# A change to a kernel

A Trainium2 kernel in raw Bass. Each change is traced through the code before it is run; then its result is given, and at the end why.

## The inputs

From the reference program:

~~~python
D_MODEL = 1024
BATCH = 1
SEQ = 256
DEPTH = 1
ROPE_THETA = 10000.0
NORM_EPS = 1e-6
Q_BLOCK = 128
MLA_HEADS = 8
MLA_NOPE_DIM = 64
MLA_ROPE_DIM = 32
MLA_QK_DIM = MLA_NOPE_DIM + MLA_ROPE_DIM
MLA_V_DIM = 64
MLA_Q_LORA = 768
MLA_KV_LORA = 256
MLA_WIDTH = MLA_HEADS * MLA_V_DIM
DIFF_HEADS = 4
DIFF_HEAD_DIM = 64
DIFF_V_DIM = 2 * DIFF_HEAD_DIM
DIFF_WIDTH = DIFF_HEADS * DIFF_V_DIM
N_BRANCHES = 2
IN_WIDTH = MLA_Q_LORA + MLA_KV_LORA + MLA_ROPE_DIM + 3 * DIFF_WIDTH + N_BRANCHES * D_MODEL
N_EXPERTS = 32
TOP_K = 4
D_EXPERT = D_MODEL
SWIGLU_ALPHA = 1.702
SWIGLU_LIMIT = 7.0
kernel_name = 'hybrid_mla_diffattn_gated_moe'
~~~

The reference program's inputs, by name, type and shape:

~~~text
x: float32 [1, 256, 1024]
attn_norm: float32 [1, 1024]
w_in: float32 [1, 1024, 4640]
mla_q_lat_norm: float32 [1, 768]
mla_kv_lat_norm: float32 [1, 256]
mla_w_uq: float32 [1, 768, 768]
mla_w_ukv: float32 [1, 256, 1024]
mla_q_norm: float32 [1, 96]
mla_k_norm: float32 [1, 96]
diff_q_norm: float32 [1, 64]
diff_k_norm: float32 [1, 64]
diff_lambda_q1: float32 [1, 64]
diff_lambda_k1: float32 [1, 64]
diff_lambda_q2: float32 [1, 64]
diff_lambda_k2: float32 [1, 64]
diff_subln: float32 [1, 128]
w_branch_mla: float32 [1, 512, 1024]
w_branch_diff: float32 [1, 512, 1024]
w_out: float32 [1, 1024, 1024]
ffn_norm: float32 [1, 1024]
w_router: float32 [1, 1024, 32]
b_router: float32 [1, 32]
w_mlp1: float32 [1, 32, 1024, 2048]
b_mlp1: float32 [1, 32, 2048]
w_mlp2: float32 [1, 32, 1024, 1024]
b_mlp2: float32 [1, 32, 1024]
~~~

## The kernel

This version passes the check below. Parts that the changes do not touch are left out, as marked.

~~~python
import math
from contextlib import ExitStack
import numpy as np
import concourse.bass as bass
from concourse import mybir
F32 = mybir.dt.float32
I32 = mybir.dt.int32
ALU = mybir.AluOpType
ACT = mybir.ActivationFunctionType
AX = mybir.AxisListType
P = 128
SEQ, D = 256, 1024
NM = SEQ // P
KD = D // P
EPS = 1e-6
HA, NOPE, ROPE_A, VA = 8, 64, 32, 64
QK_A = NOPE + ROPE_A
Q_LORA, KV_LORA = 768, 256
KQ, KKV = Q_LORA // P, KV_LORA // P
HD, DD = 4, 64
SUB, DV = 2 * HD, 2 * DD
WA, WD = HA * VA, HD * DV
LAMBDA_INIT = 0.8 - 0.6 * math.exp(-0.3 * 0)
E, TOP_K, F = 32, 4, D
ALPHA, LIMIT = 1.702, 7.0
SLOTS = 64
ROUNDS = SEQ // SLOTS
PAIRS = E // 2
JOBS = ROUNDS * PAIRS
COLS = ROUNDS * E + 2
O_Q, O_KV = 0, Q_LORA
O_DQ = Q_LORA + KV_LORA + ROPE_A
O_DK, O_DV, O_GATE = O_DQ + WD, O_DQ + 2 * WD, O_DQ + 3 * WD
# ... lines 34 to 40 stand in the diff
    out = []
    for c0, n in ((O_Q, Q_LORA // 2), (O_Q + Q_LORA // 2, Q_LORA // 2), (O_KV, KVW), (O_DQ, WD), (O_DK, WD)):
        out += [("w_in", k, KD // 2, c0, n) for k in (0, KD // 2)]
    out += [("w_uq", k, 2, 0, HA * QK_A) for k in range(0, KQ, 2)]
    out += [("w_ukv", 0, KKV, 0, HA * (NOPE + VA))]
    out += [("w_in", k, KD // 2, O_DV, WD) for k in (0, KD // 2)]
    for g in range(2 * D // HALF):
        out += [("w_in", k, KD // 2, O_GATE + g * HALF, HALF) for k in (0, KD // 2)]
    out += [("w_bd", 0, WD // P, h * HALF, HALF) for h in range(2)]
    out += [("w_ba", 0, WA // P, h * HALF, HALF) for h in range(2)]
    out += [("w_out", k, KD // 2, h * HALF, HALF) for h in range(2) for k in (0, KD // 2)]
# ... lines 52 to 57 stand in the diff
          lq1, lk1, lq2, lk2, subln, w_bmla, w_bdiff, w_out, ffn_norm, w_router, b_router,
          w1, b1, w2, b2, rope, out):
    ctx = ExitStack()
    with ctx:
        def sb(name, cols, dt=F32, parts=P):
            return ctx.enter_context(nc.sbuf_tensor(name, [parts, cols], dt))
        sems = {}
        def sem(name):
            if name not in sems:
                sems[name] = ctx.enter_context(nc.semaphore(name))
            return sems[name]
        ring = sb("ring", RING * SLOT)
        acc_r = sb("acc_r", NM * D)
# ... lines 71 to 82 stand in the diff
        v3 = lambda t, a: t.rearrange("p (a b) -> p a b", a=a)
        acc = v3(acc_r[:], NM)
        xn = v3(tok_r[:], NM)
# ... lines 86 to 96 stand in the diff
        qkaT = v3(qkT_r[:], 2 * HA)
        squares = qkT_r[:, 0:2 * HA * QK_A]
        o_b = qkd_r[:, 0:NM * WD].rearrange("p (m h d) -> p m h d", m=NM, h=HD)
        g_ffn = qkd_r[:, NM * WD:NM * WD + D]
        o_bT, o_aT = v3(qka_r[:, 0:HD * SEQ], HD), v3(qka_r[:, HD * SEQ:2 * HD * SEQ], HD)
        merged, mergedT = xn, xnT
        t_sb, tT = xn, xnT
        soft = v3(soft_r[:], 6)
        scored, probs, probsT = soft[:, 0:2], soft[:, 2:4], soft[:, 4:6]
        b1_sb, b2_sb = qkT_r[0:E, 0:2 * F], qkT_r[0:E, 2 * F:2 * F + D]
# ... lines 107 to 110 left out
        pick = qkT_r[0:E, hot_0 + 3 * NM * P:hot_0 + 3 * NM * P + P].rearrange("p (e s) -> p e s", e=2)
        xT = v3(feat_r[:, 0:KD * P], KD)
        glu, sig, lin, act_out = (v3(gate_r[:, i * D:(i + 1) * D], 2) for i in range(4))
        aT = [v3(soft_r[:, i * HALF:(i + 1) * HALF], 4) for i in range(2)]
        y_sb = soft_r[:, D:2 * D]
        fold = sb("fold", E)
        partial = sb("partial", SEQ)
        w_rt = sb("w_rt", KD * E)
# ... lines 119 to 121 left out
        b_rt = sb("b_rt", E)
        ident, before, ones = sb("ident", P), sb("before", P), sb("ones", P)
        mask = sb("mask", 3 * P)
        iota = sb("iota", SLOTS)
        eye32 = sb("eye32", COLS, parts=E)
        place, weight = sb("place", NM * COLS), sb("weight", NM * COLS)
        place_v, weight_v = v3(place[:], NM), v3(weight[:], NM)
# ... lines 129 to 131 left out
        nmax, sums, rsum = (sb(n, 2 * (SUB + HA)) for n in ("nmax", "sums", "rsum"))
        lam = sb("lam", 8)
        logit = sb("logit", NM * (E + 8))
        logit_v = v3(logit[:], NM)
        marked = sb("marked", NM * (E + 8))
        marked_v = v3(marked[:], NM)
        top = sb("top", NM * 8)
        chosen, expd = sb("chosen", NM * E), sb("expd", NM * E)
        chosen_v, expd_v = v3(chosen[:], NM), v3(expd[:], NM)
        negtop, gsum, grec = sb("negtop", NM), sb("gsum", NM), sb("grec", NM)
        weightT = sb("weightT", SEQ, parts=E)
        fullest = sb("fullest", 2)
        fullest_i = sb("fullest_i", 1, I32)
# ... lines 145 to 155 stand in the diff
        def gain(ap, n):
            return ap.rearrange("(a n) -> a n", a=1).broadcast_to([P, n])
        block = ctx.enter_context(nc.Block())
        @block.sync
        def _(sp):
            sp.dma_start(acc[:, 0], x[0:P, :]).then_inc(sem("x_landed0"), 16)
            sp.dma_start(acc[:, 1], x[P:2 * P, :]).then_inc(sem("x_landed1"), 16)
            small = [(tab[:], rope), (g_qkd[:, 0:DD], gain(dq_norm, DD)), (g_qkd[:, DD:2 * DD], gain(dk_norm, DD)),
# ... lines 164 to 166 left out
                     (g_sub[:], gain(subln, DV)), (b_rt[:], gain(b_router, E)),
                     (v3(w_rt[:], KD), w_router.rearrange("(k p) n -> p k n", p=P))]
            assert len(small) == SMALL
            for n, (name, k0, nk, c0, cols) in enumerate(HEAD):
                if n == 4:
                    sp.dma_start(g_qlat, gain(q_lat_norm, Q_LORA)).then_inc(sem("lat_gain_landed"), 16)
                    sp.dma_start(g_kvlat, gain(kv_lat_norm, KV_LORA)).then_inc(sem("lat_gain_landed"), 16)
                if 6 <= n < 6 + SMALL // 2:
                    for dst, src in small[2 * (n - 6):2 * (n - 6) + 2]:
                        sp.dma_start(dst, src).then_inc(sem("small_landed"), 16)
                if n >= RING:
                    sp.wait_ge(ring_used, n - RING + 1)
                src = matrices[name].rearrange("(k p) n -> p k n", p=P)
# ... lines 180 to 192 stand in the diff
                            dst = slot(n).rearrange("p (e g n) -> p e g n", e=2, g=2)[:, a]
# ... lines 194 to 208 stand in the diff
            sp.wait_ge(sem("stored"), 16 * NM)
        @block.gpsimd
        def _(pool):
            pool.memset(ident[:], 0.0).then_inc(sem("const_set"), 1)
            pool.memset(before[:], 1.0).then_inc(sem("const_set"), 1)
            pool.memset(ones[:], 1.0).then_inc(sem("const_set"), 1)
# ... lines 215 to 227 left out
            pool.affine_select(out=eye32[:, 0:ROUNDS * E], in_=eye32[:, 0:ROUNDS * E], compare_op=ALU.not_equal,
                               fill=1.0, base=0, pattern=[[0, ROUNDS], [-1, E]], channel_multiplier=1)\
                .then_inc(sem("tables_ready"), 1)
            for q in range(4):
                pool.affine_select(out=fold[:], in_=fold[:], compare_op=ALU.not_equal, fill=1.0, base=-E * q,
                                   pattern=[[-1, E]], channel_multiplier=1).then_inc(sem("folded"), 1)
                pool.wait_ge(sem("folded"), q + 1)
            pool.iota(iota[:], pattern=[[1, SLOTS]], base=0, channel_multiplier=0,
                      allow_small_or_imprecise_dtypes=True).then_inc(sem("tables_ready"), 1)
        @block.tensor
        def _(pe):
# ... lines 239 to 245 stand in the diff
                    arrive(n)
                    w = head_view(n)
                    for m in range(NM):
                        for k in range(k0, k0 + nk):
                            mm = pe.matmul(banks[m][:, 0:cols], left[:, k, m * P:(m + 1) * P], w[:, k - k0, :],
                                           start=(k == 0), stop=(k == kmax - 1), skip_group_check=True)
                    mm.then_inc(ring_used, 1)
            pe.wait_ge(sem("ident_ready"), 1)
            for m in range(NM):
                pe.wait_ge(sem("xg_ready"), m + 1)
                for k in range(KD):
                    mm = turn(bank[2 * m + k // 4][:, (k % 4) * P:(k % 4 + 1) * P], xn[:, m, k * P:(k + 1) * P])
# ... lines 258 to 264 left out
            def project(u, c0, n):
                i = chunk_index("w_in", 0, c0)
                product(unit(u), xnT, (i, i + 1), n, KD)
            project(0, O_Q, Q_LORA // 2)
            project(1, O_Q + Q_LORA // 2, Q_LORA // 2)
            project(2, O_KV, KVW)
            project(3, O_DQ, WD)
            for m in range(NM):
                b = unit(4 + m)
                pe.wait_ge(sem("lat_ready"), 2 * (m + 1))
                for k in range(KQ + KKV):
                    src = qlat[:, m, k * P:(k + 1) * P] if k < KQ else kvlat[:, m, (k - KQ) * P:(k - KQ + 1) * P]
                    mm = turn(b[k // 4][:, (k % 4) * P:(k % 4 + 1) * P], src)
                mm.then_inc(sem("lat_turned"), 1)
            project(6, O_DK, WD)
            bq = unit(7), unit(8)
            pe.wait_ge(sem("unit_copied"), 2 * 6)
            n0 = chunk_index("w_uq", 0, 0)
            HQ = HA * QK_A // 2
            for i in range(KQ // 2):
# ... lines 285 to 291 left out
                mm.then_inc(ring_used, 1)
# ... lines 293 to 301 left out
            mm.then_inc(ring_used, 1)
# ... lines 303 to 332 left out
            def values(s):
# ... lines 334 to 345 left out
                pe.matmul(b[:, n:2 * n], pT[:, 2 * P:3 * P], v_of(1), start=False, stop=True, skip_group_check=True)\
                  .then_inc(sem("valued"), 1)
            def gate_part(s):
# ... lines 349 to 358 left out
                if q % 2:
                    mm.then_inc(ring_used, 1)
# ... lines 361 to 380 left out
            pe.wait_ge(sem("qkaT_copied"), HA)
# ... lines 382 to 384 left out
            def o_b_turn(m):
# ... lines 386 to 389 left out
                mm.then_inc(sem("o_turned"), 1)
# ... lines 391 to 398 left out
            for m in range(NM):
                for i in range(HD):
                    mm = turn(bank[2 + m][:, i * P:(i + 1) * P],
                              o_a[:, m, 2 * i:2 * i + 2, :].rearrange("p a b -> p (a b)"))
                mm.then_inc(sem("o_turned"), 1)
            product((bank[4], bank[5]), o_bT, (chunk_index("w_bd", 0, HALF),), HALF, 4)
            pe.wait_ge(sem("oT_copied"), 4)
            for h in range(2):
                product((bank[2 * h], bank[2 * h + 1]), o_aT, (chunk_index("w_ba", 0, h * HALF),), HALF, 4)
            def turn_half(src, h, done, ready):
                for m in range(NM):
                    pe.wait_ge(ready, 2 * h + m + 1)
                    for i in range(4):
                        k = 4 * h + i
                        mm = turn(bank[4 + 2 * h + m][:, i * P:(i + 1) * P], src[:, m, k * P:(k + 1) * P])
# ... lines 414 to 416 left out
            for h in range(2):
                n = chunk_index("w_out", 0, h * HALF)
                for i in range(2):
                    if h == 0:
                        pe.wait_ge(sem("mergedT_copied"), 2 * (i + 1))
                    product((bank[2 * h], bank[2 * h + 1]), mergedT, (n + i,), HALF, KD)
# ... lines 423 to 425 left out
            wr = v3(w_rt[:], KD)
            for i in range(2):
                pe.wait_ge(sem("tT_copied"), 2 * (i + 1))
                for q in range(4):
                    k = 4 * i + q
                    mm = pe.matmul(bank[0][q * E:(q + 1) * E, 0:SEQ], wr[:, k, :], tT[:, k, :],
                                   start=(i == 0), stop=(i == 1), skip_group_check=True)
# ... lines 433 to 435 left out
            for m in range(NM):
                mm = pe.matmul(bank[1][:, m * E:(m + 1) * E], partial[:, m * P:(m + 1) * P], fold[:],
                               start=True, stop=True, skip_group_check=True)
            mm.then_inc(sem("logits"), 1)
            pe.wait_ge(sem("chosen"), NM)
            pe.matmul(bank[2][:, 0:E], before[:], chosen_v[:, 0], start=True, stop=True, skip_group_check=True)
# ... lines 442 to 462 stand in the diff
                        mm = pe.matmul(bank[6 + k // 4][:, (k % 4) * P:(k % 4 + 1) * P], t_sb[:, m, k * P:(k + 1) * P],
# ... lines 464 to 489 stand in the diff
                                               w[:, e, g, :], start=False, stop=(k == KD - 1), skip_group_check=True)
                        mm.then_inc(ring_used, 1)
                        if f == 1 and k == 5:
                            pe.wait_ge(sem("act_ready0"), j + 1)
                            turn_act(0)
# ... lines 495 to 501 stand in the diff
                                           aT[k // 4][:, k % 4, e * SLOTS:(e + 1) * SLOTS], w[:, e, h, :],
                                           start=(k == 0), stop=(k == KD - 1), skip_group_check=True)
                    mm.then_inc(ring_used, 1)
                    if k == 2:
                        pe.wait_ge(sem("act_ready1"), j + 1)
                        turn_act(1)
                        pe.wait_ge(sem("gated_ready"), j + 1)
# ... lines 509 to 538 stand in the diff
            act.wait_ge(sem("const_set"), 8)
            for m in range(NM):
                act.wait_ge(sem(f"x_landed{m}"), 16)
                act.activation(qkd_r[:, m * D:(m + 1) * D], acc[:, m], ACT.Square, accum_out=ssq[:, m:m + 1])\
                   .then_inc(sem("x_squared"), 1)
            act.wait_ge(sem("x_squared"), NM)
            act.activation(ssq[:, 0:NM], ssq[:, 0:NM], ACT.Sqrt, bias=eps[:], scale=1.0 / D).then_inc(sem("x_rooted"), 1)
            for i in (1, 3):
                act.wait_ge(sem("xgT_turned"), i + 1)
                act.copy(xnT[:, 4:8, (i // 2) * P:(i // 2 + 1) * P], v3(bank[i][:], 4)).then_inc(sem("xnT_copied"), 1)
            act.wait_ge(sem("x_inverted"), 1)
            def project_copy(u, m, dst, n):
                act.activation(dst, bank[2 * (u % 4) + m][:, 0:n], ACT.Copy, scale=rstd[:, m:m + 1])\
                   .then_inc(sem("unit_copied"), 1)
            act.wait_ge(sem("xgT_turned"), 4)
            for u, c0 in enumerate((O_Q, O_Q + Q_LORA // 2, O_KV)):
                act.wait_ge(ring_used, chunk_index("w_in", 4, c0) + 1)
                for m in range(NM):
                    if u < 2:
                        project_copy(u, m, qlat[:, m, u * Q_LORA // 2:(u + 1) * Q_LORA // 2], Q_LORA // 2)
                    else:
                        project_copy(u, m, kvlat[:, m, :], KVW)
            act.wait_ge(sem("unit_copied"), 6)
            for m in range(NM):
                act.activation(xn[:, m, 0:Q_LORA], qlat[:, m], ACT.Square, accum_out=ssq[:, 4 + m:5 + m])\
                   .then_inc(sem("lat_squared"), 1)
                act.activation(xn[:, m, Q_LORA:], kvlat[:, m, 0:KV_LORA], ACT.Square, accum_out=ssq[:, 6 + m:7 + m])\
                   .then_inc(sem("lat_squared"), 1)
            act.wait_ge(sem("lat_squared"), 4)
            act.activation(ssq[:, 4:6], ssq[:, 4:6], ACT.Sqrt, bias=eps[:], scale=1.0 / Q_LORA).then_inc(sem("lat_rooted"), 1)
            act.activation(ssq[:, 6:8], ssq[:, 6:8], ACT.Sqrt, bias=eps[:], scale=1.0 / KV_LORA).then_inc(sem("lat_rooted"), 1)
            act.wait_ge(ring_used, chunk_index("w_in", 4, O_DQ) + 1)
            for m in range(NM):
                project_copy(3, m, qkd[:, m, 0:SUB, :].rearrange("p a b -> p (a b)"), WD)
            for m in range(NM):
                act.wait_ge(sem("lat_turned"), m + 1)
                for i in range(2):
                    act.copy(latT[:, 4 * i:4 * i + 4, m * P:(m + 1) * P], v3(bank[2 * ((4 + m) % 4) + i][:], 4))\
                       .then_inc(sem("unit_copied"), 1)
            act.wait_ge(ring_used, chunk_index("w_in", 4, O_DK) + 1)
# ... lines 579 to 588 left out
            act.wait_ge(ring_used, chunk_index("w_uq", 4, 0) + 1)
# ... lines 590 to 593 left out
            act.wait_ge(ring_used, chunk_index("w_ukv", 0, 0) + 1)
            for i in range(2):
                for m in range(NM):
                    b = bank[2 * ((9 + i) % 4) + m][:].rearrange("p (h d) -> p h d", h=4)
                    act.copy(qka[:, m, HA + 4 * i:HA + 4 * i + 4, 0:NOPE], b[:, :, 0:NOPE]).then_inc(sem("k_copied"), 1)
                    act.copy(va[:, m, 4 * i:4 * i + 4, :], b[:, :, NOPE:]).then_inc(sem("unit_copied"), 1)
# ... lines 600 to 619 left out
            act.wait_ge(ring_used, chunk_index("w_in", 4, O_DV) + 1)
# ... lines 621 to 630 left out
            def probsT_copy(s):
                act.wait_ge(sem("probs_turned"), s + 1)
                if s >= 2:
                    act.wait_ge(sem("valued"), s - 1)
                act.copy(probsT[:, s % 2], bank[2 + s % 2][:, 0:3 * P]).then_inc(sem("probsT_copied"), 1)
            def gates_copy(s):
                if s % 4 == 3:
                    g = s // 4
                    act.wait_ge(ring_used, chunk_index("w_in", 4, O_GATE + g * HALF) + 1)
# ... lines 640 to 643 left out
            for lo, hi in ((0, SUB), (SUB, SUB + HA)):
                if lo:
                    for i in range(HA):
                        act.wait_ge(sem("qka_turned"), i + 1)
                        act.copy(qkaT[0:QK_A, 2 * i:2 * i + 2, :], v3(bank[i % 6][0:QK_A, :], 2)).then_inc(sem("qkaT_copied"), 1)
                for s in range(lo, hi + 1):
# ... lines 650 to 655 left out
                    if s == SUB + 1:
                        for m in range(NM):
                            act.wait_ge(sem("ob_diffed"), m + 1)
# ... lines 659 to 664 left out
            act.wait_ge(sem("scores"), SUB + HA)
            act.dma_start(b1_sb, b1).then_inc(sem("bias_landed"), 16)
            act.dma_start(b2_sb, b2).then_inc(sem("bias_landed"), 16)
            act.wait_ge(sem("qkd_turned"), NM)
            act.dma_start(g_ffn, gain(ffn_norm, D)).then_inc(sem("ffn_gain_landed"), 16)
            def oT_copy(i):
                act.wait_ge(sem("o_turned"), i + 1)
                dst = o_bT if i < 2 else o_aT
                act.copy(dst[:, :, (i % 2) * P:(i % 2 + 1) * P], v3(bank[i][:], 4)).then_inc(sem("oT_copied"), 1)
# ... lines 674 to 680 left out
            for i in range(4):
                h, m = i // 2, i % 2
                act.wait_ge(sem("merged_turned"), i + 1)
                act.copy(mergedT[:, 4 * h:4 * h + 4, m * P:(m + 1) * P], v3(bank[4 + i][:], 4))\
                   .then_inc(sem("mergedT_copied"), 1)
            for h in range(2):
                for m in range(NM):
                    act.wait_ge(sem("h_ready"), 2 * h + m + 1)
                    act.activation(gate_r[:, (2 * h + m) * HALF:(2 * h + m + 1) * HALF], acc[:, m, h * HALF:(h + 1) * HALF],
                                   ACT.Square, accum_out=ssq[:, 50 + 2 * h + m:51 + 2 * h + m]).then_inc(sem("h_squared"), 1)
            for i in range(4):
                h, m = i // 2, i % 2
                act.wait_ge(sem("t_turned"), i + 1)
                act.copy(tT[:, 4 * h:4 * h + 4, m * P:(m + 1) * P], v3(bank[4 + i][:], 4)).then_inc(sem("tT_copied"), 1)
            act.wait_ge(sem("h_summed"), 1)
            act.activation(ssq[:, 54:56], ssq[:, 54:56], ACT.Sqrt, bias=eps[:], scale=1.0 / D).then_inc(sem("h_rooted"), 1)
            act.wait_ge(sem("partials"), 1)
            act.copy(partial[:], bank[0][:, 0:SEQ]).then_inc(sem("partial_copied"), 1)
            def xT_copy():
                for i in range(2):
                    act.copy(xT[:, 4 * i:4 * i + 4, :], v3(bank[6 + i][:], 4)).then_inc(sem("xT_copied"), 1)
            act.wait_ge(sem("gathered"), 1)
            xT_copy()
# ... lines 704 to 727 stand in the diff
            with act.Fori(1, ROUNDS) as r:
                with act.If(most > r * SLOTS):
                    with act.Fori(0, PAIRS) as p_:
                        pair(r * PAIRS + p_)
        @block.vector
        def _(dve):
            chain = [0]
            def link(ins):
                chain[0] += 1
                ins.then_inc(sem("dve_chain"), 1)
                dve.wait_ge(sem("dve_chain"), chain[0])
            tt, ts, stt = dve.tensor_tensor, dve.tensor_scalar, dve.scalar_tensor_tensor
            dve.memset(logit_v[:, :, E:], -SENTINEL).then_inc(sem("sentinels"), 1)
            dve.wait_ge(sem("gain_landed"), 16)
            for m in range(NM):
                dve.wait_ge(sem(f"x_landed{m}"), 16)
                tt(xn[:, m], acc[:, m], g_attn, ALU.mult).then_inc(sem("xg_ready"), 1)
            for i in (0, 2):
                dve.wait_ge(sem("xgT_turned"), i + 1)
                dve.tensor_copy(xnT[:, 0:4, (i // 2) * P:(i // 2 + 1) * P], v3(bank[i][:], 4)).then_inc(sem("xnT_copied"), 1)
# ... lines 748 to 750 left out
            link(tt(scratch_m[:, 0:2 * DD], lam_in[:, 0:2 * DD], lam_in[:, 2 * DD:], ALU.mult))
            dve.tensor_reduce(lam[:, 0:2], v3(scratch_m[:, 0:2 * DD], 2), AX.X, ALU.add).then_inc(sem("lambda_summed"), 1)
            dve.wait_ge(sem("lat_rooted"), 2)
            dve.wait_ge(sem("lat_gain_landed"), 32)
            link(dve.reciprocal(rstd[:, 4:8], ssq[:, 4:8]))
            for m in range(NM):
                stt(qlat[:, m], qlat[:, m], rstd[:, 4 + m:5 + m], g_qlat, ALU.mult, ALU.mult).then_inc(sem("lat_ready"), 1)
                stt(kvlat[:, m, 0:KV_LORA], kvlat[:, m, 0:KV_LORA], rstd[:, 6 + m:7 + m], g_kvlat, ALU.mult, ALU.mult)\
                    .then_inc(sem("lat_ready"), 1)
            tab_v = tab[:].rearrange("p (m c) -> p m c", m=NM)
            def norm(qk, m, n, width, r):
                t4 = qk[:, m]
                link(tt(t4, t4, r.unsqueeze(2).broadcast_to([P, 2 * n, width]), ALU.mult))
            def scale_gain(qk, m, n, width, gains):
                t4 = qk[:, m]
                for i in range(2):
                    g = gains[:, i * width:(i + 1) * width].unsqueeze(1).broadcast_to([P, n, width])
                    ins = tt(t4[:, i * n:(i + 1) * n], t4[:, i * n:(i + 1) * n], g, ALU.mult)
# ... lines 769 to 772 left out
            def rotate(qk, m, n, width, rot, tab0, tmp, done):
# ... lines 774 to 782 left out
                tt(a, x1, cos, ALU.mult).then_inc(sem("rotated"), 1)
                tt(b, x2, sin, ALU.mult).then_inc(sem("rotated"), 1)
                tt(c, x2, cos, ALU.mult).then_inc(sem("rotated"), 1)
                tt(d, x1, sin, ALU.mult).then_inc(sem("rotated"), 1)
# ... lines 787 to 789 left out
                tt(x2, c, d, ALU.add).then_inc(done, 1)
# ... lines 791 to 807 left out
            def scale_mask(s):
# ... lines 809 to 812 left out
                stt(scored[:, s % 2], bank[s % 2][:, 0:3 * P], scale, mask[:], ALU.mult, ALU.add).then_inc(sem("scored"), 1)
# ... lines 814 to 818 left out
            def head_out(s):
                dve.wait_ge(sem("exped"), 2 * (s + 1))
                link(dve.reciprocal(rsum[:, 2 * s:2 * s + 2], sums[:, 2 * s:2 * s + 2]))
                dve.wait_ge(sem("valued"), s + 1)
                n = DV if s < SUB else VA
                dst = o_raw[:, :, s, :] if s < SUB else o_a[:, :, s - SUB, :]
# ... lines 825 to 827 left out
            for s in range(SUB + 1):
# ... lines 829 to 832 left out
                if s < 6:
# ... lines 834 to 841 left out
                    else:
                        rotate(qka, m, HA, QK_A, ROPE_A, 0, qkT_r, sem("qka_ready"))
# ... lines 844 to 848 left out
            def diff_piece(s):
                if s == SUB:
                    dve.wait_ge(sem("headed"), SUB)
                    dve.wait_ge(sem("qkd_turned"), NM)
                    for m in range(NM):
                        stt(o_b[:, m], pairs[:, m, :, 1], lam[:, 5:6], pairs[:, m, :, 0], ALU.mult, ALU.add)\
                            .then_inc(sem("ob_diffed"), 1)
                elif s == SUB + 2:
                    for m in range(NM):
                        dve.wait_ge(sem("ob_squared"), m + 1)
                        dve.tensor_reduce(ssq[:, 40 + HD * m:40 + HD * (m + 1)], v3(tok_r[:, m * WD:(m + 1) * WD], HD),
                                          AX.X, ALU.add).then_inc(sem("ob_summed"), 1)
# ... lines 861 to 875 left out
            def gate(name, h, g0, b0):
                dve.wait_ge(ring_used, chunk_index(name, 0, h * HALF) + 1)
                for m in range(NM):
                    g = gates[:, m, g0 + h * HALF:g0 + (h + 1) * HALF]
                    tt(g, bank[b0 + m][:], g, ALU.mult).then_inc(sem("branch_gated"), 1)
# ... lines 881 to 892 left out
            for h in range(2):
                dve.wait_ge(ring_used, chunk_index("w_out", 4, h * HALF) + 1)
                c = slice(h * HALF, (h + 1) * HALF)
                for m in range(NM):
                    tt(acc[:, m, c], bank[2 * h + m][:], acc[:, m, c], ALU.add).then_inc(sem("h_ready"), 1)
                for m in range(NM):
                    dve.wait_ge(sem("h_ready"), 2 * h + m + 1)
                    tt(t_sb[:, m, c], acc[:, m, c], g_ffn[:, c], ALU.mult).then_inc(sem("hg_ready"), 1)
            dve.wait_ge(sem("h_squared"), 4)
            tt(ssq[:, 54:56], ssq[:, 50:52], ssq[:, 52:54], ALU.add).then_inc(sem("h_summed"), 1)
            dve.wait_ge(sem("h_rooted"), 1)
            link(dve.reciprocal(rstd[:, 54:56], ssq[:, 54:56]))
            dve.wait_ge(sem("t_turned"), 4)
            for m in range(NM):
                ts(t_sb[:, m], t_sb[:, m], rstd[:, 54 + m:55 + m], None, ALU.mult).then_inc(sem("t_scaled"), 1)
            dve.wait_ge(sem("scores"), SUB + HA)
            dve.tensor_copy(pick, eye32[:, 0:2].unsqueeze(2).broadcast_to([E, 2, SLOTS])).then_inc(sem("pick_ready"), 1)
            dve.wait_ge(sem("logits"), 1)
            dve.wait_ge(sem("sentinels"), 1)
            for m in range(NM):
                link(stt(logit_v[:, m, 0:E], bank[1][:, m * E:(m + 1) * E], rstd[:, 54 + m:55 + m], b_rt[:],
                         ALU.mult, ALU.add))
                t8 = top[:, 8 * m:8 * m + 8]
                link(dve.max(t8, logit_v[:, m]))
                ts(negtop[:, m:m + 1], t8[:, 0:1], -1.0, None, ALU.mult).then_inc(sem("top_negated"), 1)
                dve.wait_ge(sem("top_negated"), m + 1)
                link(dve.memset(t8[:, TOP_K:8], -SENTINEL))
                link(dve.match_replace(marked_v[:, m], t8, logit_v[:, m], SENTINEL))
                ts(chosen_v[:, m], marked_v[:, m, 0:E], SENTINEL, None, ALU.is_ge).then_inc(sem("chosen"), 1)
            FAR = 1024.0
            iota_b = iota[:].unsqueeze(1).broadcast_to([P, 2, SLOTS])
            def spread(ap, parts=P):
                return ap.unsqueeze(2).broadcast_to([parts, 2, SLOTS])
            dve.wait_ge(sem("places"), 1)
            for m in range(NM):
                stt(marked_v[:, m, 0:E], bank[2][:, m * E:(m + 1) * E], FAR, chosen_v[:, m], ALU.add, ALU.mult)\
                    .then_inc(sem("placing"), 1)
            for m in range(NM):
                dve.wait_ge(sem("placing"), m + 1)
                ts(place_v[:, m, 0:E], marked_v[:, m, 0:E], -FAR, None, ALU.add).then_inc(sem("placed"), 1)
            for m in range(NM):
                dve.wait_ge(sem("placed"), m + 1)
                ins = tt(onehot[:, m], iota_b, spread(place_v[:, m, 0:2]), ALU.is_equal)
            ins.then_inc(sem("onehot_ready"), 1)
            for m in range(NM):
                dve.wait_ge(sem("router_exped"), m + 1)
                link(tt(expd_v[:, m], expd_v[:, m], chosen_v[:, m], ALU.mult))
# ... lines 940 to 971 stand in the diff
                dve.wait_ge(sem("gathered"), j + 1)
                dve.wait_ge(sem("gated_ready"), j + 1)
# ... lines 974 to 980 stand in the diff
                    dve.wait_ge(sem(f"lin_ready{f}"), 2 * j + 1)
                    stt(lin[:, f], lin[:, f], 1.0, glu[:, f], ALU.add, ALU.mult).then_inc(sem(f"lin_ready{f}"), 1)
                    dve.wait_ge(sem(f"lin_ready{f}"), 2 * j + 2)
# ... lines 984 to 1003 stand in the diff
SMALL = 12
def rope_tables():
    cols = []
    for dim in (ROPE_A, DD):
        inv = (1.0 / (np.float32(10000.0) ** (np.arange(0, dim, 2, dtype=np.float32) / np.float32(dim)))).astype(np.float32)
        ang = np.arange(SEQ, dtype=np.float32)[:, None] * inv[None, :]
        cols += [np.cos(ang).astype(np.float32), np.sin(ang).astype(np.float32)]
    tabs = np.concatenate(cols, axis=1)
# ... lines 1012 to 1016 left out
def kernel(**inputs):
# ... lines 1018 to 1025 left out
    out = nc.dram_tensor("out_h", [SEQ, D], F32, kind="ExternalOutput").ap()
    build(nc, *args, out)
    r = _run(nc, [arrays], core_ids=[0])
    return r.results[0]["out_h"].reshape(1, SEQ, D)
~~~

## The check

Each version is built for the chip and then run in the instruction-level simulator with its race detector on. The run must end, and the outputs must be finite and agree with the reference within bounds. A version can fail by a data race, a semaphore race, a deadlock, NaN or inf, wrong values, a read of memory that it has not written, or a refusal by the build. The simulator fills memory that was never written with NaN and refuses most reads of bytes that still belong to an earlier tile.

## Change 1, to the kernel above

~~~diff
--- before.py
+++ after.py
@@ -34,7 +34,11 @@
 KVW = KV_LORA + ROPE_A
 HALF = 512
 RING, SLOT = 12, 2048
+EXTRA = 4
+WIDE = RING + EXTRA
 JOB_CHUNKS = 3 * KD
+CYCLE = 2 * JOB_CHUNKS
+assert CYCLE % WIDE == 0
 BIG = 1e30
 SENTINEL = 3e38
 def head_chunks():
@@ -52,6 +56,14 @@
     return out
 HEAD = head_chunks()
 NHEAD = len(HEAD)
+def slot_of(n):
+    if n < NHEAD:
+        return n % RING
+    s = (n - NHEAD) % WIDE
+    return RING + s if s < EXTRA else (NHEAD + s - EXTRA) % RING
+def lap_of(n):
+    s = slot_of(n)
+    return sum(slot_of(i) == s for i in range(min(n + 1, NHEAD))) + (0 if n < NHEAD else (n - NHEAD) // WIDE + 1)
 def chunk_index(matrix, k, c0):
     return next(n for n, (w, k0, nk, c, _) in enumerate(HEAD) if (w, c) == (matrix, c0) and k0 <= k < k0 + nk)
 def build(nc, x, attn_norm, w_in, q_lat_norm, kv_lat_norm, w_uq, w_ukv, q_norm, k_norm, dq_norm, dk_norm,
@@ -71,12 +83,10 @@
         tok_r = sb("tok_r", NM * D)
         feat_r = sb("feat_r", KD * SEQ)
         gate_r = sb("gate_r", NM * 2 * D)
-        qlat_r = sb("qlat_r", NM * Q_LORA)
-        kvlat_r = sb("kvlat_r", NM * KVW)
+        lat_r = sb("lat_r", NM * (Q_LORA + KVW))
         qkd_r = sb("qkd_r", NM * 2 * WD)
         qka_r = sb("qka_r", NM * 2 * HA * QK_A)
-        dv_r = sb("dv_r", NM * WD)
-        va_r = sb("va_r", NM * WA)
+        v_r = sb("v_r", NM * (WD + WA))
         latT_r = sb("latT_r", (KQ + KKV) * SEQ)
         qkT_r = sb("qkT_r", 2 * HA * SEQ)
         soft_r = sb("soft_r", 6 * 384)
@@ -86,11 +96,11 @@
         xnT = v3(feat_r[:], KD)
         gates = v3(gate_r[:], NM)
         g_attn, g_qlat, g_kvlat = gate_r[:, 0:D], gate_r[:, D:D + Q_LORA], gate_r[:, D + Q_LORA:D + Q_LORA + KV_LORA]
-        qlat, kvlat = v3(qlat_r[:], NM), v3(kvlat_r[:], NM)
-        o_a = qlat_r[:, 0:NM * WA].rearrange("p (m h d) -> p m h d", m=NM, h=HA)
+        qlat, kvlat = v3(lat_r[:, 0:NM * Q_LORA], NM), v3(lat_r[:, NM * Q_LORA:], NM)
+        o_a = lat_r[:, 0:NM * WA].rearrange("p (m h d) -> p m h d", m=NM, h=HA)
         qkd = qkd_r[:].rearrange("p (m h d) -> p m h d", m=NM, h=2 * SUB)
         qka = qka_r[:].rearrange("p (m h d) -> p m h d", m=NM, h=2 * HA)
-        dv, va = v3(dv_r[:], NM), va_r[:].rearrange("p (m h d) -> p m h d", m=NM, h=HA)
+        dv, va = v3(v_r[:, 0:NM * WD], NM), v_r[:, NM * WD:].rearrange("p (m h d) -> p m h d", m=NM, h=HA)
         latT = v3(latT_r[:], KQ + KKV)
         o_raw = latT_r[:].rearrange("p (m h d) -> p m h d", m=NM, h=SUB)
         dqkT = v3(tok_r[:], SUB)
@@ -145,11 +155,12 @@
         scratch_m = sb("scratch_m", 4 * DD)
         bank = [ctx.enter_context(nc.psum_tensor(f"bank{i}", [P, HALF], F32)) for i in range(8)]
         matrices = {"w_in": w_in, "w_uq": w_uq, "w_ukv": w_ukv, "w_bd": w_bdiff, "w_ba": w_bmla, "w_out": w_out}
-        landed = [sem(f"landed{s}") for s in range(RING)]
+        landed = [sem(f"landed{s}") for s in range(WIDE)]
         ring_used = sem("ring_used")
+        extra = [latT_r[:], v_r[:], lat_r[:, 0:SLOT], qka_r[:, 0:SLOT]]
         def slot(n, cols=SLOT):
-            s = n % RING
-            return ring[:, s * SLOT:s * SLOT + cols]
+            s = slot_of(n)
+            return ring[:, s * SLOT:s * SLOT + cols] if s < RING else extra[s - RING]
         def head_view(n):
             _, _, nk, _, cols = HEAD[n]
             return v3(slot(n, nk * cols), nk)
@@ -180,13 +191,24 @@
                 for a in range(2):
                     ks = slice(a * nk // 2, (a + 1) * nk // 2)
                     sp.dma_start(head_view(n)[:, ks, :], src[:, k0 + ks.start:k0 + ks.stop, c0:c0 + cols])\
-                      .then_inc(landed[n % RING], 16)
+                      .then_inc(landed[slot_of(n)], 16)
             w1_v = w1.rearrange("e (k p) (g h n) -> e k p h g n", p=P, g=2, h=2)
             w2_v = w2.rearrange("e (k p) n -> e k p n", p=P)
-            def load_pair(j, pair):
+            def load_pair(i, pair, cycle):
                 for c in range(JOB_CHUNKS):
-                    n = NHEAD + c
-                    sp.wait_ge(ring_used, JOB_CHUNKS * j + n - RING + 1)
+                    n = NHEAD + i * JOB_CHUNKS + c
+                    if n - NHEAD >= WIDE or not isinstance(cycle, int):
+                        sp.wait_ge(ring_used, CYCLE * cycle + n - WIDE + 1)
+                    elif n - NHEAD >= EXTRA:
+                        sp.wait_ge(ring_used, n - EXTRA - RING + 1)
+                    elif c == 0:
+                        sp.wait_ge(sem("ob_diffed"), NM)
+                    elif c == 1:
+                        sp.wait_ge(sem("valued"), SUB + HA)
+                    elif c == 2:
+                        sp.wait_ge(sem("o_turned"), 4)
+                    else:
+                        sp.wait_ge(ring_used, chunk_index("w_ba", 0, HALF) + 1)
                     for a in range(2):
                         if c < 2 * KD:
                             src = w1_v[2 * pair + a, c % KD, :, c // KD]
@@ -194,15 +216,19 @@
                         else:
                             src = w2_v[2 * pair + a, c - 2 * KD]
                             dst = slot(n).rearrange("p (e n) -> p e n", e=2)[:, a]
-                        sp.dma_start(dst, src).then_inc(landed[n % RING], 16)
-            with sp.Fori(0, PAIRS) as j:
-                load_pair(j, j)
+                        sp.dma_start(dst, src).then_inc(landed[slot_of(n)], 16)
+            for i in range(2):
+                load_pair(i, i, 0)
+            with sp.Fori(1, PAIRS // 2) as j:
+                for i in range(2):
+                    load_pair(i, 2 * j + i, j)
             sp.wait_ge(sem("counted"), 1)
             most = sp.value_load(fullest_i[0:1, 0:1], min_val=0, max_val=SEQ)
             with sp.Fori(1, ROUNDS) as r:
                 with sp.If(most > r * SLOTS):
-                    with sp.Fori(0, PAIRS) as p_:
-                        load_pair(r * PAIRS + p_, p_)
+                    with sp.Fori(0, PAIRS // 2) as j:
+                        for i in range(2):
+                            load_pair(i, 2 * j + i, r * (PAIRS // 2) + j)
             sp.wait_ge(sem("finished"), 1)
             for m in range(NM):
                 sp.dma_start(out[m * P:(m + 1) * P, :], acc[:, m]).then_inc(sem("stored"), 16)
@@ -239,7 +265,7 @@
             def turn(dst, src, rows=P):
                 return pe.transpose(dst, src, ident[0:rows, 0:rows])
             def arrive(n):
-                pe.wait_ge(landed[n % RING], 32 * (n // RING + 1))
+                pe.wait_ge(landed[slot_of(n)], 32 * lap_of(n))
             def product(banks, left, chunks, cols, kmax):
                 for n in chunks:
                     _, k0, nk, _, _ = HEAD[n]
@@ -442,21 +468,14 @@
             pe.matmul(bank[2][:, E:2 * E], ones[:], chosen_v[:, 0], start=True, stop=False, skip_group_check=True)
             pe.matmul(bank[2][:, E:2 * E], before[:], chosen_v[:, 1], start=False, stop=True, skip_group_check=True)\
               .then_inc(sem("places"), 1)
-            def start_sum():
-                for m in range(NM):
-                    mm = pe.matmul(bank[0][:, 0:E], ones[:], chosen_v[:, m], start=(m == 0), stop=(m == 1),
+            def weights_turn():
+                for m in range(NM):
+                    mm = pe.matmul(bank[3][:, 0:E], ones[:], chosen_v[:, m], start=(m == 0), stop=(m == 1),
                                    skip_group_check=True)
                 mm.then_inc(sem("counts"), 1)
-                pe.wait_ge(sem("weights_ready"), NM)
-                for m in range(NM):
-                    mm = turn(bank[1][0:E, m * P:(m + 1) * P], weight_v[:, m, 0:E])
+                for m in range(NM):
+                    mm = turn(bank[2][0:E, SEQ + m * P:SEQ + (m + 1) * P], weight_v[:, m, 0:E])
                 mm.then_inc(sem("weights_turned"), 1)
-                pe.wait_ge(sem("weightT_copied"), 1)
-                pe.wait_ge(sem("bias_landed"), 32)
-                for m in range(NM):
-                    for h in range(2):
-                        pe.matmul(bank[2 + 2 * m + h][:], weightT[:, m * P:(m + 1) * P], b2_sb[:, h * HALF:(h + 1) * HALF],
-                                  start=True, stop=True, skip_group_check=True).then_inc(sem("b2_done"), 1)
             def gather():
                 for k in range(KD):
                     for m in range(NM):
@@ -464,26 +483,30 @@
                                        onehot[:, m].rearrange("p e s -> p (e s)"),
                                        start=(m == 0), stop=(m == 1), skip_group_check=True)
                 mm.then_inc(sem("gathered"), 1)
-            def pair_arrive(j, c):
-                n = NHEAD + c
-                pe.wait_ge(landed[n % RING], 32 * (JOB_CHUNKS // RING) * j + 32 * (n // RING + 1))
+            def pair_arrive(i, cycle, c):
+                n = NHEAD + i * JOB_CHUNKS + c
+                pe.wait_ge(landed[slot_of(n)], 32 * (CYCLE // WIDE) * cycle + 32 * lap_of(n))
                 return slot(n)
             def turn_act(half):
                 for c in range(4):
                     mm = turn(bank[6 + half][:, c * P:(c + 1) * P], act_out[:, half, c * P:(c + 1) * P])
                 mm.then_inc(sem(f"act_turned{half}"), 1)
-            def pair(j):
+            def pair(i, cycle, first=False):
+                j = 2 * cycle + i
                 pe.wait_ge(sem("xT_copied"), 2 * j + 2)
                 pe.wait_ge(sem("pick_ready"), j + 1)
                 for f in range(2):
                     ug, ul = bank[2 * f], bank[2 * f + 1]
-                    pe.wait_ge(sem("acc_added"), 4 * j + 2 + 2 * f)
+                    if not first:
+                        pe.wait_ge(sem("acc_added"), 4 * j - 2 + 2 * f)
+                    else:
+                        pe.wait_ge(sem("bias_landed"), 32)
                     for g, b in enumerate((ug, ul)):
                         c0 = g * F + f * HALF
                         pe.matmul(b[:], pick.rearrange("p e s -> p (e s)"), b1_sb[:, c0:c0 + HALF],
                                   start=True, stop=False, skip_group_check=True)
                     for k in range(KD):
-                        w = pair_arrive(j, f * KD + k).rearrange("p (e g n) -> p e g n", e=2, g=2)
+                        w = pair_arrive(i, cycle, f * KD + k).rearrange("p (e g n) -> p e g n", e=2, g=2)
                         for g, b in enumerate((ug, ul)):
                             for e in range(2):
                                 mm = pe.matmul(b[e * SLOTS:(e + 1) * SLOTS, :], xT[:, k, e * SLOTS:(e + 1) * SLOTS],
@@ -495,7 +518,7 @@
                 for k in range(KD):
                     if k % 4 == 0:
                         pe.wait_ge(sem(f"aT_copied{k // 4}"), j + 1)
-                    w = pair_arrive(j, 2 * KD + k).rearrange("p (e h n) -> p e h n", e=2, h=2)
+                    w = pair_arrive(i, cycle, 2 * KD + k).rearrange("p (e h n) -> p e h n", e=2, h=2)
                     for h in range(2):
                         for e in range(2):
                             mm = pe.matmul(bank[4 + h][e * SLOTS:(e + 1) * SLOTS, :],
@@ -509,30 +532,36 @@
                         for m in range(NM):
                             mm = turn(bank[2][:, m * P:(m + 1) * P], gated[:, m].rearrange("p e s -> p (e s)"))
                         mm.then_inc(sem("gated_turned"), 1)
+                        if first:
+                            weights_turn()
                 pe.wait_ge(sem("y_copied"), 2 * j + 2)
                 pe.wait_ge(sem("gatedT_copied"), j + 1)
+                if first:
+                    pe.wait_ge(sem("weightT_copied"), 1)
+                    pe.wait_ge(sem("counted"), 1)
                 for m in range(NM):
                     for h in range(2):
+                        if first:
+                            pe.matmul(bank[2 * m + h][:], weightT[:, m * P:(m + 1) * P], b2_sb[:, h * HALF:(h + 1) * HALF],
+                                      start=True, stop=False, skip_group_check=True)
                         pe.matmul(bank[2 * m + h][:], gatedT[:, m * P:(m + 1) * P], y_sb[:, h * HALF:(h + 1) * HALF],
-                                  start=True, stop=True, skip_group_check=True).then_inc(sem("scattered"), 1)
+                                  start=not first, stop=True, skip_group_check=True).then_inc(sem("scattered"), 1)
                 pe.wait_ge(sem("onehot_ready"), j + 2)
                 gather()
             pe.wait_ge(sem("onehot_ready"), 1)
             pe.wait_ge(sem("t_scaled"), 2)
             gather()
-            start_sum()
-            pe.wait_ge(sem("counted"), 1)
-            for name in ("gated_turned", "act_turned0", "act_turned1"):
-                pe.sem_inc(sem(name), 1)
-            pe.sem_inc(sem("scattered"), 4)
-            with pe.Fori(0, PAIRS) as j:
-                pair(j)
-            pe.wait_ge(sem("counted"), 1)
+            pair(0, 0, first=True)
+            pair(1, 0)
+            with pe.Fori(1, PAIRS // 2) as j:
+                pair(0, j)
+                pair(1, j)
             most = pe.value_load(fullest_i[0:1, 0:1], min_val=0, max_val=SEQ)
             with pe.Fori(1, ROUNDS) as r:
                 with pe.If(most > r * SLOTS):
-                    with pe.Fori(0, PAIRS) as p_:
-                        pair(r * PAIRS + p_)
+                    with pe.Fori(0, PAIRS // 2) as j:
+                        pair(0, r * (PAIRS // 2) + j)
+                        pair(1, r * (PAIRS // 2) + j)
         @block.scalar
         def _(act):
             act.dma_start(g_attn, gain(attn_norm, D)).then_inc(sem("gain_landed"), 16)
@@ -704,24 +733,28 @@
             for m in range(NM):
                 act.wait_ge(sem("top_negated"), m + 1)
                 act.activation(expd_v[:, m], logit_v[:, m, 0:E], ACT.Exp, bias=negtop[:, m:m + 1]).then_inc(sem("router_exped"), 1)
-            act.wait_ge(sem("weights_turned"), 1)
-            act.copy(weightT[:], bank[1][0:E, 0:SEQ]).then_inc(sem("weightT_copied"), 1)
-            def pair(j):
+            def pair(j, first=False):
                 for f in range(2):
                     act.wait_ge(sem(f"glu_ready{f}"), j + 1)
                     act.activation(sig[:, f], glu[:, f], ACT.Sigmoid, scale=ALPHA).then_inc(sem(f"sig_ready{f}"), 1)
-                    act.wait_ge(sem(f"act_turned{f}"), j + 2)
+                    act.wait_ge(sem(f"act_turned{f}"), j + 1)
                     act.wait_ge(ring_used, JOB_CHUNKS * j + NHEAD)
                     act.copy(aT[f], v3(bank[6 + f][:], 4)).then_inc(sem(f"aT_copied{f}"), 1)
-                act.wait_ge(sem("gated_turned"), j + 2)
-                act.wait_ge(sem("scattered"), 4 * j + 4)
+                act.wait_ge(sem("gated_turned"), j + 1)
+                if not first:
+                    act.wait_ge(sem("scattered"), 4 * j)
+                else:
+                    act.wait_ge(sem("weights_turned"), 1)
                 act.copy(gatedT, bank[2][:, 0:SEQ]).then_inc(sem("gatedT_copied"), 1)
+                if first:
+                    act.copy(weightT[:], bank[2][0:E, SEQ:]).then_inc(sem("weightT_copied"), 1)
                 act.wait_ge(ring_used, JOB_CHUNKS * j + NHEAD + JOB_CHUNKS)
                 for h in range(2):
                     act.copy(y_sb[:, h * HALF:(h + 1) * HALF], bank[4 + h][:]).then_inc(sem("y_copied"), 1)
                 act.wait_ge(sem("gathered"), j + 2)
                 xT_copy()
-            with act.Fori(0, PAIRS) as j:
+            pair(0, first=True)
+            with act.Fori(1, PAIRS) as j:
                 pair(j)
             act.wait_ge(sem("counted"), 1)
             most = act.value_load(fullest_i[0:1, 0:1], min_val=0, max_val=SEQ)
@@ -940,32 +973,18 @@
                 link(dve.tensor_reduce(gsum[:, m:m + 1], expd_v[:, m], AX.X, ALU.add))
                 link(dve.reciprocal(grec[:, m:m + 1], gsum[:, m:m + 1]))
                 ts(weight_v[:, m, 0:E], expd_v[:, m], grec[:, m:m + 1], None, ALU.mult).then_inc(sem("weights_ready"), 1)
-            dve.wait_ge(sem("counts"), 1)
-            link(dve.tensor_reduce(fullest[:, 0:1], bank[0][:, 0:E], AX.X, ALU.max))
-            dve.tensor_copy(fullest_i[:], fullest[:, 0:1]).then_inc(sem("counted"), 1)
-            for i in range(2 * NM):
-                m, h = i // 2, i % 2
-                dve.wait_ge(sem("b2_done"), i + 1)
-                a = acc[:, m, h * HALF:(h + 1) * HALF]
-                tt(a, bank[2 + i][:], a, ALU.add).then_inc(sem("acc_added"), 1)
-            dve.memset(place_v[:, :, ROUNDS * E:], -FAR).then_inc(sem("place_pad"), 1)
-            dve.wait_ge(sem("weights_ready"), NM)
-            for m in range(NM):
-                for r in range(1, ROUNDS):
-                    ts(place_v[:, m, r * E:(r + 1) * E], marked_v[:, m, 0:E], -FAR - SLOTS * r, None, ALU.add)\
-                        .then_inc(sem("placed"), 1)
-                    dve.tensor_copy(weight_v[:, m, r * E:(r + 1) * E], weight_v[:, m, 0:E]).then_inc(sem("placed"), 1)
-            dve.wait_ge(sem("placed"), NM + 2 * NM * (ROUNDS - 1))
-            dve.wait_ge(sem("place_pad"), 1)
             def onehots(j):
                 for m in range(NM):
                     ins = tt(onehot[:, m], iota_b, spread(place_v[:, m, bass.ds(2 * j, 2)]), ALU.is_equal)
                 return ins
             def picks(j):
                 return dve.tensor_copy(pick, spread(eye32[:, bass.ds(2 * j, 2)], E))
-            def pair(j):
+            def pair(j, first=False):
                 dve.wait_ge(sem("onehot_ready"), j + 1)
-                dve.wait_ge(sem("gated_turned"), j + 1)
+                if first:
+                    dve.wait_ge(sem("weights_ready"), NM)
+                else:
+                    dve.wait_ge(sem("gated_turned"), j)
                 for m in range(NM):
                     ins = tt(gated[:, m], onehot[:, m], spread(weight_v[:, m, bass.ds(2 * j, 2)]), ALU.mult)
                 ins.then_inc(sem("gated_ready"), 1)
@@ -974,7 +993,8 @@
                 onehots(j + 1).then_inc(sem("onehot_ready"), 1)
                 for f in range(2):
                     dve.wait_ge(ring_used, JOB_CHUNKS * j + NHEAD + KD * (f + 1))
-                    dve.wait_ge(sem(f"act_turned{f}"), j + 1)
+                    if not first:
+                        dve.wait_ge(sem(f"act_turned{f}"), j)
                     ts(glu[:, f], bank[2 * f][:], LIMIT, None, ALU.min).then_inc(sem(f"glu_ready{f}"), 1)
                     ts(lin[:, f], bank[2 * f + 1][:], LIMIT, -LIMIT, ALU.min, ALU.max).then_inc(sem(f"lin_ready{f}"), 1)
                     dve.wait_ge(sem(f"glu_ready{f}"), j + 1)
@@ -984,20 +1004,33 @@
                     dve.wait_ge(sem(f"sig_ready{f}"), j + 1)
                     tt(act_out[:, f], lin[:, f], sig[:, f], ALU.mult).then_inc(sem(f"act_ready{f}"), 1)
                 picks(j + 1).then_inc(sem("pick_ready"), 1)
+                if first:
+                    dve.wait_ge(sem("counts"), 1)
+                    link(dve.tensor_reduce(fullest[:, 0:1], bank[3][:, 0:E], AX.X, ALU.max))
+                    dve.tensor_copy(fullest_i[:], fullest[:, 0:1]).then_inc(sem("counted"), 1)
                 for i in range(2 * NM):
                     m, h = i // 2, i % 2
-                    dve.wait_ge(sem("scattered"), 4 * j + i + 5)
+                    dve.wait_ge(sem("scattered"), 4 * j + i + 1)
                     a = acc[:, m, h * HALF:(h + 1) * HALF]
                     tt(a, bank[i][:], a, ALU.add).then_inc(sem("acc_added"), 1)
-            with dve.Fori(0, PAIRS) as j:
+            pair(0, first=True)
+            dve.memset(place_v[:, :, ROUNDS * E:], -FAR).then_inc(sem("place_pad"), 1)
+            for m in range(NM):
+                for r in range(1, ROUNDS):
+                    ts(place_v[:, m, r * E:(r + 1) * E], marked_v[:, m, 0:E], -FAR - SLOTS * r, None, ALU.add)\
+                        .then_inc(sem("placed"), 1)
+                    dve.tensor_copy(weight_v[:, m, r * E:(r + 1) * E], weight_v[:, m, 0:E]).then_inc(sem("placed"), 1)
+            dve.wait_ge(sem("placed"), NM + 2 * NM * (ROUNDS - 1))
+            dve.wait_ge(sem("place_pad"), 1)
+            with dve.Fori(1, PAIRS) as j:
                 pair(j)
-            dve.wait_ge(sem("acc_added"), 4 + 4 * PAIRS)
+            dve.wait_ge(sem("acc_added"), 4 * PAIRS)
             most = dve.value_load(fullest_i[0:1, 0:1], min_val=0, max_val=SEQ)
             with dve.Fori(1, ROUNDS) as r:
                 with dve.If(most > r * SLOTS):
                     with dve.Fori(0, PAIRS) as p_:
                         pair(r * PAIRS + p_)
-                    dve.wait_ge(sem("acc_added"), 4 * PAIRS * (r + 1) + 4)
+                    dve.wait_ge(sem("acc_added"), 4 * PAIRS * (r + 1))
                     dve.sem_inc(sem("rounds_added"), 1)
             dve.sem_inc(sem("finished"), 1)
 TABLES = 5
~~~

### Trace

1. Hunks, in order.
- Constants: `EXTRA = 4`, `WIDE = 16`, `CYCLE = 48`; 48 % 16 = 0.
- `slot_of`, `lap_of`: expert chunks rotate over 16 slots.
- `lat_r`, `v_r` replace four tensors at the same total size; views follow.
- `landed` grows to 16; `extra` = `latT_r`, `v_r`, `lat_r`, `qka_r`, 2048 columns each.
- SP: `load_pair(i, pair, cycle)`, four guards for the extra slots, loops in twos.
- PE: `arrive`; `start_sum` becomes `weights_turn` (counts to bank 3, weights to `bank[2][0:E, SEQ:]`); b2 joins pair 0's scatter; the `sem_inc` offsets go.
- ACT: offsets lowered, `weightT` copied in pair 0.
- DVE: `fullest` read in pair 0; table fill moved after it.

2. Slots and laps. HEAD has 10+3+1+2+8+2+2+4 = 32 chunks. Expert chunk t = n−32 has s = t % 16; s 0..3 gives slots 12..15, s 4..15 gives (28+s) % 12 = 8..11, 0..7. Head laps: slots 0..7 three times, 8..11 twice. n=32: lap 1, `landed12` ≥ 32. n=36: slot 8, lap 3, 96. n=40: slot 0, lap 4, 128. n=79: slot 7, lap 6, 192; cycle 1, n=47: 96 + 32·4 = 224, the next lap. Each load adds 2·16. The counts agree.

3. SP reuse waits. t 4..15 of cycle 0: `n - EXTRA - RING + 1`; n=36 waits 21 and slot 8 last held chunk 20; n=47 waits 32 for chunk 31. Later: cycle 1, n=32 is chunk 80, waits 48+32−15 = 65 for chunk 64, same slot. `cycle` is the int 0 only in the peeled calls. Rounds run as a prefix, so cycle 8r+j stays consecutive.

4. Extra slots. Widths: `latT_r` 2048, `v_r` 2048, `lat_r` 2112, `qka_r` 3072.
- `latT_r`: `o_raw` is read by the two `ob_diffed` instructions; SP waits for both. `pairs` is defined in lines left out.
- `v_r`: read by `values`, `valued` reaches 16.
- `lat_r`: `o_a` is read by the turns that bring `o_turned` to 4; `kvlat` was consumed before `qka`.
- `qka_r[0:2048]`: `o_bT`, `o_aT`; the last reader is chunk 27 (`w_ba`, HALF), waited as 28.

Can SP stall PE? All 32 head loads are issued before these waits, so no guard depends on a later load.

5. Removed offsets. With no `sem_inc`, PE increments `act_turned{f}` and `gated_turned` once a pair, `scattered` four times. ACT waits j+1, DVE waits j, or 4j+i+1. `acc_added` is 4(j+1) after pair j; pair 1 waits 2 and 4, releasing banks 0,1 then 2,3. Last: 4·16 = 64. All reachable.

6. Pair 0 lost `acc_added` ≥ 2 and 4. Are banks 0..3 free? Bank 0's `partial` copy precedes `logits` (its wait is in left-out lines). Bank 1 is read by the `logit_v` instructions, linked before `chosen`, which PE awaits. Bank 2 is read under `placing`, before `onehot_ready` ≥ 1, awaited before `gather()`. `bias_landed` ≥ 32 covers `b1_sb` and `b2_sb`. Free.

7. `weights_turn` dropped `pe.wait_ge(sem("weights_ready"), NM)`. It runs after `gated_ready` ≥ 1, which DVE raises after `dve.wait_ge(sem("weights_ready"), NM)`. Bank 3's `lin` read completes under `lin_ready1`, before `act_ready1`, which PE has waited for; bank 2's `glu` read likewise through `glu_ready1`. Covered.

8. Bank 2 sharing. Gated turns fill columns 0..255, weight turns columns 256..511 on partitions 0..31. The Trainium skill's "PSUM — Partial Sum Buffer" says two engines on one bank and quadrant collide even at disjoint columns. ACT waits `weights_turned` before either copy, so PE has finished. PE's scatter waits `gatedT_copied`, `weightT_copied` and `counted`; the last follows DVE's linked read of bank 3. No DVE access of bank 2 falls between. The `start` flags of the weight turns clear bits only; the gated data stays.

9. Cycle check in pair 0. DVE: `act_ready1`, `picks(1)`, then `counts`. PE raises `counts` at k = 2 after `act_ready1` and `gated_ready`. ACT's `weights_turned` comes from the same place; `aT_copied1` precedes it on ACT and is needed only at k = 4. `counted` then frees PE. No cycle.

10. Values. Each scatter bank takes `weightT`·`b2_sb` with start, then `gatedT`·`y_sb` without, both over 128 partitions and 512 columns: b2 enters `acc` once. PE's and DVE's `value_load` follow `counted` (PE directly, DVE through `scattered`).

11. Moved table fill, writes. Pairs 0..14 read `place_v` and `weight_v` columns below 32. Pair 15's `onehots(16)` reads columns 32,33, written after pair 0 and awaited by `placed` ≥ 14. Pad columns 128,129 are under `place_pad`. No early read.

12. Moved table fill, neighbours. Pair 0's accesses use the int j: `onehots(1)` reads columns 2,3 and `gated` reads columns 0,1, disjoint from the writes at 32 and up. The read of `weight_v[:, m, 0:E]` lost its adjacent wait, but `weights_ready` ≥ 2 was awaited by DVE inside pair 0. `marked_v[:, m, 0:E]` was awaited by `placing`. Closed.

13. Same-engine and cross-pair hazards after pair 0. Does pair 1's `gated` write race PE's read? `gated_turned` ≥ 1 orders it. Does `acc` update race? Pair 1's adds wait `scattered` ≥ 5.., which PE raises after `acc_added` ≥ 2 and 4. In pair 0 the adds write `acc` after ACT's Square (`h_squared` ≥ 4 awaited by DVE) and the `hg_ready` reads, which precede `t_turned` ≥ 4. `picks(1)` overwrites `pick` after `ring_used` ≥ 48, a later matmul than the `pick` readers, and matmuls complete in order per "TensorE: Matmul & The Clock Gate". In pair 0, `glu` overwrites columns of `gate_r` last written under `h_squared`, and `lin` columns last written under `branch_gated`; `aT` and `y_sb` reuse `soft_r` after `valued`.

14. Do expert buffers alias the extra slots? `xT` is in `feat_r`, `t_sb` in `tok_r`, `pick`, `b1_sb` in `qkT_r`, `g_ffn` in `qkd_r`. `onehot`, `gated`, `gatedT` are defined in left-out lines beside `hot_0`; `pick` sits at `hot_0 + 3 * NM * P` of `qkT_r`. Where `lam_in` lives is also left out. No printed view in the expert phase names `latT_r`, `v_r`, `lat_r` or `qka_r`.

15. Semaphores. `landed{s}`: two DMAs, waited only at the full 32; the next load to a slot follows the `ring_used` wait, itself after PE's arrival wait. Four semaphores added, `b2_done` dropped. SBUF does not grow. `rounds_added` and `finished` follow `acc_added` at 64(r+1). Waits on `ob_diffed`, `valued`, `o_turned` are at final totals.

16. Weighing. No printed line gives an unordered access, an unreachable count or a wrong sum. The riskiest new access is the DMA overwrite of `qka_r[:, 0:SLOT]`, closed by `sp.wait_ge(ring_used, chunk_index("w_ba", 0, HALF) + 1)`; next is bank 2's sharing, closed by `act.wait_ge(sem("weights_turned"), 1)`. The forecast is a pass, with a data race the likeliest alternative.

Verdict before the run: it passes the check (chance of passing: 66 in 100).

### Result

The version passed the check.

## Why change 1 passed

A near version failed with a data race:

~~~text
PsumBankConflict: PSUM bank conflict (core 0): Activation READ(bank2) and the earlier PE WRITE(bank2) both use PSUM bank 2, partitions 0-31, and nothing orders them: the earlier instruction is PE instruction #635 and engine Activation is only synchronized with PE instructions through #631.
Prior Instruction I-2490 :  PE Matmult out=[dt.float32@bank2_set+384:[[512, 32], [1, 128]]] in=[dt.float32@ident_set:[[128, 128], [1, 128]], dt.float32@weight_set+130:[[260, 128], [1, 32]]] start_tensor_calc=True stop_tensor_calc=True is_transpose=True tile_size=(128, 32) tile_position=(0, 0)  update:S[weights_turned]++1
[cut]
~~~

From that version to this one:

~~~diff
--- before.py
+++ after.py
@@ -744,7 +744,8 @@
                 if not first:
                     act.wait_ge(sem("scattered"), 4 * j)
+                else:
+                    act.wait_ge(sem("weights_turned"), 1)
                 act.copy(gatedT, bank[2][:, 0:SEQ]).then_inc(sem("gatedT_copied"), 1)
                 if first:
-                    act.wait_ge(sem("weights_turned"), 1)
                     act.copy(weightT[:], bank[2][0:E, SEQ:]).then_inc(sem("weightT_copied"), 1)
                 act.wait_ge(ring_used, JOB_CHUNKS * j + NHEAD + JOB_CHUNKS)
~~~

The tightest place is PSUM bank 2 in pair 0. The gated turns fill columns 0..255, and `weights_turn()` now follows them with transposes into `bank[2][0:E, SEQ + m * P:SEQ + (m + 1) * P]`, columns 256..511 on partitions 0..31. ACT reads the bank twice. The Trainium skill's "PSUM — Partial Sum Buffer" gives the rule: two engines on one bank and quadrant collide even at disjoint columns. The message applies the same rule.

The line that keeps it right is `act.wait_ge(sem("weights_turned"), 1)`, placed before `act.copy(gatedT, bank[2][:, 0:SEQ])`. The near version had it only before the `weightT` copy. Its message names the PE side: `bank2_set+384` is SEQ + P, the m = 1 turn, reading `weight_set+130` and raising `weights_turned`. ACT was synchronized through #631 against #635, a gap of four, which fits the two `counts` matmuls and two turns issued after `gated_turned`. The ACT read is cut from the message; it is likely the `gatedT` copy, guarded only by `gated_turned`.

The kernel before the change needed no such wait there: its weight turns went to `bank[1]` in `start_sum()`. A chip run is not run.

The trace in hindsight. Step 8 decided it: it named the bank rule and the `weights_turned` wait before either copy, the line that separates this version from the near one. Step 16 ranked that risk second, behind the DMA into `qka_r`. The counts of steps 2, 3, 5 and 11 recount as written.

Steps 4 (`pairs`), 6 (bank 0's `partial` wait) and 14 (`onehot`, `gated`, `gatedT`) rested on left-out lines. Step 6 declared banks 0..3 free without tracing bank 3; its `h_ready` reads are awaited by DVE before `t_scaled`, which PE awaits. The pass settles these doubts for the simulator's check only.

To carry over. When a change moves a PE write into unused columns of a PSUM bank that another engine reads, check that every read of that bank and quadrant is ordered before or after the new write (PE has waited for the read, or the read waits for the write), including reads of the other columns.
